# A change to a kernel

A Trainium2 kernel in raw Bass. Each change is traced through the code before it is run; then its result is given, and at the end why.

## The inputs

From the reference program:

~~~python
D_MODEL = 1024
BATCH = 1
SEQ = 256
DEPTH = 2
CHUNK = 64
Q_BLOCK = 128
EPS = 1e-6
NEG = -1e30
T5_BUCKETS = 32
T5_MAX_DIST = 128
MLA_HEADS = 8
MLA_NOPE = 64
MLA_ROPE = 32
MLA_V = 64
MLA_QK = MLA_NOPE + MLA_ROPE
MLA_Q_RANK = 384
MLA_KV_RANK = 256
ROPE_THETA = 10000.0
SWA_HEADS = 8
SWA_KV_HEADS = 2
SWA_GROUP = SWA_HEADS // SWA_KV_HEADS
SWA_HEAD_DIM = 64
SWA_WINDOW = 128
SWA_BAND = SWA_WINDOW // CHUNK
CA_HEADS = 16
CA_HEAD_DIM = 64
CA_LEFT_CHUNKS = 8
CA_REL_PAST = 256
CA_REL_SIZE = CA_REL_PAST + CHUNK
PEER_HEADS = 8
PEER_N_KEYS = 128
PEER_N_EXPERTS = PEER_N_KEYS * PEER_N_KEYS
PEER_HALF = 128
PEER_TOPK = 16
PEER_TOKEN_BLOCK = 128
MLA_IN = MLA_Q_RANK + MLA_KV_RANK + MLA_ROPE
SWA_IN = (SWA_HEADS + 2 * SWA_KV_HEADS) * SWA_HEAD_DIM
EVEN_IN = MLA_IN + SWA_IN
EVEN_MIX = MLA_HEADS * MLA_V + SWA_HEADS * SWA_HEAD_DIM
ODD_IN = 3 * CA_HEADS * CA_HEAD_DIM
ODD_MIX = CA_HEADS * CA_HEAD_DIM
N_EVEN = (DEPTH + 1) // 2
N_ODD = DEPTH // 2
def setup_inputs(seed: int = 0) -> dict:
    key = jax.random.key(seed)
    ks = iter(jax.random.split(key, 32))
    nrm = lambda shape, s: jax.random.normal(next(ks), shape, jnp.float32) * s
    gain = lambda shape: 1.0 + 0.02 * jax.random.normal(next(ks), shape, jnp.float32)
    return {
        "x": nrm((BATCH, SEQ, D_MODEL), 1.0),
        "t5_bias": nrm((T5_BUCKETS, SWA_HEADS), 0.5),
        "norm_mix": gain((DEPTH, D_MODEL)),
        "norm_ffn": gain((DEPTH, D_MODEL)),
        "ev_w_in": nrm((N_EVEN, D_MODEL, EVEN_IN), D_MODEL ** -0.5),
        "ev_w_out": nrm((N_EVEN, EVEN_MIX, D_MODEL), 0.5 * EVEN_MIX ** -0.5),
        "mla_g_cq": gain((N_EVEN, MLA_Q_RANK)),
        "mla_w_uq": nrm((N_EVEN, MLA_Q_RANK, MLA_HEADS, MLA_QK), MLA_Q_RANK ** -0.5),
        "mla_g_ckv": gain((N_EVEN, MLA_KV_RANK)),
        "mla_w_ukv": nrm((N_EVEN, MLA_KV_RANK, MLA_HEADS, MLA_NOPE + MLA_V), MLA_KV_RANK ** -0.5),
        "mla_g_q": gain((N_EVEN, MLA_QK)),
        "mla_g_k": gain((N_EVEN, MLA_QK)),
        "swa_g_q": gain((N_EVEN, SWA_HEAD_DIM)),
        "swa_g_k": gain((N_EVEN, SWA_HEAD_DIM)),
        "swa_sinks": nrm((N_EVEN, SWA_HEADS), 0.5),
        "od_w_in": nrm((N_ODD, D_MODEL, ODD_IN), D_MODEL ** -0.5),
        "od_w_out": nrm((N_ODD, ODD_MIX, D_MODEL), 0.5 * ODD_MIX ** -0.5),
        "ca_g_q": gain((N_ODD, CA_HEAD_DIM)),
        "ca_g_k": gain((N_ODD, CA_HEAD_DIM)),
        "ca_rel_bias": nrm((N_ODD, CA_HEADS, CA_REL_SIZE), 0.5),
        "peer_w_query": nrm((DEPTH, D_MODEL, PEER_HEADS, 2, PEER_HALF), D_MODEL ** -0.5),
        "peer_sub_keys": nrm((DEPTH, PEER_HEADS, 2, PEER_N_KEYS, PEER_HALF), PEER_HALF ** -0.5),
        "peer_u": nrm((DEPTH, PEER_N_EXPERTS, D_MODEL), D_MODEL ** -0.5),
        "peer_v": nrm((DEPTH, PEER_N_EXPERTS, D_MODEL), PEER_HEADS ** -0.5),
    }
def setup_inputs(seed=0):
    import zlib
    import numpy as np
    out = dict(_drawn_inputs(seed))
    spreads = {}
    factors = {'norm_mix': 2.95,
     'mla_g_cq': 4.515,
     'mla_g_ckv': 3.985,
     'mla_g_q': 4.513,
     'mla_g_k': 4.277,
     'swa_g_q': 4.339,
     'swa_g_k': 4.568,
     'swa_sinks': 7.803,
     'ca_g_q': 8.0,
     'ca_g_k': 8.0}
    for name, (base, spread) in spreads.items():
        noise = np.random.default_rng([zlib.crc32(name.encode()), seed]).standard_normal(out[name].shape)
        drawn = base * np.exp(spread * noise) if base else spread * noise
        out[name] = __import__('jax').numpy.asarray(drawn.astype(out[name].dtype))
    for name, factor in factors.items():
        out[name] = (out[name] * factor).astype(out[name].dtype)
    return out
~~~

## The kernel

This version passes the check below. Parts that the changes do not touch are left out, as marked.

~~~python
import concourse.bass as bass
import numpy as np
from concourse import mybir
from concourse.alu_op_type import AluOpType as ALU
from contextlib import ExitStack
F32 = mybir.dt.float32
F32R = mybir.dt.float32r
BF16 = mybir.dt.bfloat16
U32 = mybir.dt.uint32
ACT = mybir.ActivationFunctionType
AX = mybir.AxisListType
P = 128
D = 1024
T = 256
B = T // P
DC = D // P
DEPTH = 2
CHUNK = 64
EPS = 1e-6
BIG_NEG = -1e30
MLA_H, MLA_NOPE, MLA_ROPE, MLA_V = 8, 64, 32, 64
MLA_QK = MLA_NOPE + MLA_ROPE
QR, KVR = 384, 256
LAT = QR + KVR
SWA_H, SWA_KV, HD = 8, 2, 64
SWA_COL = LAT + MLA_ROPE
SWA_V_COL = SWA_COL + (SWA_H + SWA_KV) * HD
EVEN_IN = SWA_V_COL + SWA_KV * HD
T5_BUCKETS, T5_MAX = 32, 128
CA_H = 16
REL = 320
REL0 = 256
NK = 128
PH, TOPK = 8, 16
SLOTS = PH * TOPK
R = 4
# ... lines 37 to 39 left out
WIN = {0: 12, 1: 24}
STREAM = {}
_at = 0
for _layer in range(DEPTH):
    for _name, _count in (("in", WIN[_layer]), ("uq", 3 if _layer == 0 else 0),
                          ("ukv", 2 if _layer == 0 else 0), ("out", 8), ("wq", 2 * PH),
                          ("u", NK), ("v", NK)):
# ... lines 47 to 53 stand in the diff
    exact = nb // 2
    n = np.abs(rel)
    large = exact + (np.log(np.maximum(n, 1).astype(np.float32) / exact)
                     / np.float32(np.log(T5_MAX / exact)) * (nb - exact)).astype(np.int32)
    bucket = np.where(rel > 0, nb, 0) + np.where(n < exact, n, np.minimum(large, nb - 1))
    return (np.arange(T5_BUCKETS)[:, None] == bucket[None, :]).astype(np.float32)
def constants():
    inv = np.float32(10000.0) ** (-np.arange(0, MLA_ROPE, 2, dtype=np.float32) / np.float32(MLA_ROPE))
    ang = np.arange(T, dtype=np.float32)[:, None] * inv[None, :]
    c = np.zeros((P, C_END), np.float32)
# ... lines 64 to 69 left out
def trunk(nc, io, out, t5_scratch):
    ctx = ExitStack()
    with ctx:
        def sb(name, shape, dt=F32):
            return ctx.enter_context(nc.sbuf_tensor(name, shape, dt))
# ... lines 75 to 78 left out
        def sem(name):
            return ctx.enter_context(nc.semaphore(name))
        x = sb("x", [P, B, D])
        big = sb("big", [P, NK * T])
        ring, w_lo = sb_shared("ring", [P, R, 1024], "w_lo", [P, R, 1024], F32R)
        w_hi = sb("w_hi", [P, R, 1024], F32R)
        h_hi, factor_l = sb_shared("h_hi", [P, DC, T], "factor_l", [P, 2, 8, P], F32)
        h_lo, factor_r = sb_shared("h_lo", [P, DC, T], "factor_r", [P, 2, 8, P], F32)
        g_hi = sb("g_hi", [P, 2, T], F32R)
        g_lo = sb("g_lo", [P, 2, T], F32R)
        const = sb("const", [P, C_END])
        gain = sb("gain", [P, G_END])
        grow = sb("grow", [P, 2 * MLA_QK])
# ... lines 92 to 97 left out
        stat = sb("stat", [P, 64])
        rstd = sb("rstd", [P, 64])
        small = sb("small", [P, 192])
        ps = ctx.enter_context(nc.psum_tensor("ps", [P, 8, 512], F32))
        cos = const[:, C_COS:C_SIN].rearrange("p (b f) -> p b f", b=B)
        sin = const[:, C_SIN:C_IOTA].rearrange("p (b f) -> p b f", b=B)
        iota = const[:, C_IOTA:C_IDENT]
        ident = const[:, C_IDENT:C_HALF]
        def view(at, size, parts=P):
            return big[0:parts, at:at + size]
# ... lines 108 to 110 left out
        used = sem("used")
        consts_in = sem("consts_in")
        consts_neg = sem("consts_neg")
        dve_link = sem("dve_link")
# ... lines 115 to 122 left out
        S = {(la, n): sem(f"{n}_{la}") for la in range(DEPTH) for n in (
            "squares", "meansq", "invrms", "normed", "transposed", "gained", "split_hi", "split_lo",
            "bias_clear", "bias_in", "bias_neg", "proj_ready", "qk_turned", "qk_ready", "scores",
            "biased", "exped", "summed", "p_normed", "p_turned", "p_ready", "heads_done",
            "keys_in", "unit_out", "score_banks", "scores_kept", "search_done", "gate_exp",
            "gates_ready", "slots_turned", "slots_ready", "onehots", "l_ready", "r_ready", "g_ready",
# ... lines 129 to 136 stand in the diff
            counts[s.name] = counts.get(s.name, 0) + 1
            ins.then_inc(s, 1)
            eng.wait_ge(s, counts[s.name])
        def source(layer, name, i):
            return io[f"{name}{layer}"][i]
        WIDTH = {(0, "in"): 960, (0, "uq"): 768}
# ... lines 143 to 147 left out
        def load(sp, layer, name, i):
            k = STREAM[layer, name] + i
            w = width(layer, name)
            if k >= R:
                sp.wait_ge(used, k - R + 1)
            sp.dma_start(ring[:, k % R, 0:w], source(layer, name, i)).then_inc(ring_full[k % R], 16)
        def load_loop(sp, layer, name):
            k0 = STREAM[layer, name]
            with sp.Fori(0, NK // R) as g:
                for j in range(R):
                    src = source(layer, name, g * R + j)
                    freed = g * R + (k0 + j - R + 1)
                    lower_first(sp, src.offset * 4, freed)
                    sp.wait_ge(used, freed)
                    sp.dma_start(ring[:, (k0 + j) % R, :], src).then_inc(ring_full[(k0 + j) % R], 16)
        def split_hi(act, k0, i, w=1024):
            g, j = i if isinstance(i, tuple) else (i // R, i % R)
            slot, turn = (k0 + j) % R, (k0 + j) // R
            act.wait_ge(ring_full[slot], (g + turn + 1) * 16)
            nc.scalar.activation(w_hi[:, slot, 0:w], ring[:, slot, 0:w], ACT.Copy).then_inc(hi_ready, 1)
        def split_lo(dve, k0, i, w=1024):
            g, j = i if isinstance(i, tuple) else (i // R, i % R)
            slot = (k0 + j) % R
            dve.wait_ge(hi_ready, g * R + (k0 + j + 1))
            nc.vector.tensor_tensor(w_lo[:, slot, 0:w], ring[:, slot, 0:w],
                                    w_hi[:, slot, 0:w].bitcast(F32), ALU.subtract).then_inc(lo_ready, 1)
        def product(acc, lhs, rhs, start, stop):
            nc.tensor.matmul(acc, lhs[0], rhs[0], start=start, stop=False)
            nc.tensor.matmul(acc, lhs[0], rhs[1], start=False, stop=False)
            return nc.tensor.matmul(acc, lhs[1], rhs[0], start=False, stop=stop)
        def acts(c, b):
            return h_hi[:, c, b * P:(b + 1) * P], h_lo[:, c, b * P:(b + 1) * P]
# ... lines 180 to 183 left out
        def acc_bank(b, n):
            return 4 + 2 * b + n
# ... lines 186 to 190 left out
        def norm_act(act, la, which):
# ... lines 192 to 204 left out
            for q in range(4):
                act.wait_ge(S[la, "gained"], 2 * n + q + 1)
                b, half = divmod(q, 2)
                src = view(4096 + q * 512, 512).rearrange("p (c t) -> p c t", c=4)
# ... lines 209 to 215 left out
        def norm_dve(dve, la, which):
# ... lines 217 to 229 left out
            for q in range(4):
                half = q % 2
                dve.wait_ge(S[la, "transposed"], 2 * n + q + 1)
                nc.vector.tensor_tensor(
# ... lines 234 to 236 left out
                    ALU.mult).then_inc(S[la, "gained"], 1)
            for q in range(4):
                b, half = divmod(q, 2)
                dve.wait_ge(S[la, "split_hi"], 4 * n + q + 1)
                src = view(4096 + q * 512, 512).rearrange("p (c t) -> p c t", c=4)
                at = (slice(None), slice(4 * half, 4 * half + 4), slice(b * P, (b + 1) * P))
                nc.vector.tensor_tensor(h_lo[at], src, h_hi[at].bitcast(F32),
                                        ALU.subtract).then_inc(S[la, "split_lo"], 1)
        def norm_pe(pe, la, which):
# ... lines 246 to 253 left out
            pe.wait_ge(S[la, "split_lo"], 4 * n + 4)
        PROJ = 0
        KV = PROJ + B * EVEN_IN
        QK = KV + B * 1024
# ... lines 258 to 260 left out
        QKT = SWAD + B * 4 * HD
        SQT = QKT + 16 * T
        SKT = SQT + 4 * T
        MASK = SKT + 2 * T
        EBIAS = MASK + T
        EP = EBIAS + 8 * 3 * P
        ESQ = EP
        PCOLS = 3 * P + 2
        LATG = EP + 3200
        EPT = EP + CA_H * PCOLS
# ... lines 271 to 273 left out
        OBIAS = OQKT + 16 * T
        OP = OBIAS + 16 * 3 * P
# ... lines 276 to 278 left out
        proj = view(PROJ, B * EVEN_IN).rearrange("p (b n) -> p b n", b=B)
        kv = view(KV, B * 1024).rearrange("p (b n) -> p b n", b=B)
        qk = view(QK, B * 16 * MLA_QK).rearrange("p (r d) -> p r d", d=MLA_QK)
        swan = view(SWAN, B * 10 * HD).rearrange("p (b h d) -> p b h d", b=B, d=HD)
        swad = view(SWAD, B * 4 * HD).rearrange("p (b h d) -> p b h d", b=B, d=HD)
        latn = view(LATN, B * LAT).rearrange("p (b n) -> p b n", b=B)
        latg = view(LATG, 5 * T).rearrange("p (c t) -> p c t", c=5)
        qkT = view(QKT, 16 * T, MLA_QK).rearrange("p (r t) -> p r t", r=16)
        sqT = view(SQT, 4 * T).rearrange("p (r t) -> p r t", r=4)
        skT = view(SKT, 2 * T).rearrange("p (r t) -> p r t", r=2)
        oqk = view(OQK, B * 2048).rearrange("p (b n) -> p b n", b=B)
        ov = view(OV, B * 1024).rearrange("p (b n) -> p b n", b=B)
        oqkT = view(OQKT, 16 * T).rearrange("p (r t) -> p r t", r=16)
        T5_AT = EPT + 4 * T
        t5 = view(T5_AT, SWA_H, T5_BUCKETS)
# ... lines 294 to 300 stand in the diff
            return view(at, h * (b + 1) * P).rearrange("p (h k) -> p h k", h=h)
        def bias_dmas(sp, la):
            h = SWA_H if la == 0 else CA_H
            table = t5_scratch if la == 0 else io["rel"]
            for c in range(T // CHUNK):
                first = max(0, c - 2) if la == 0 else 0
                keys = (c + 1 - first) * CHUNK
                q0 = (c % 2) * CHUNK
                src = bass.AP(tensor=table.tensor, offset=REL0 - (c - first) * CHUNK,
                              ap=[[h * REL - 1, CHUNK], [REL, h], [1, keys]])
                sp.dma_start(bias_tile(la, c // 2)[q0:q0 + CHUNK, :, first * CHUNK:(c + 1) * CHUNK],
                             src).then_inc(S[la, "bias_in"], 16)
        class Head:
            def __init__(self, la, h):
# ... lines 315 to 337 left out
                at = (EP if la == 0 else OP) + h * PCOLS
# ... lines 339 to 351 left out
        def heads_pe(pe, la):
            pe.wait_ge(S[la, "qk_ready"], 8)
            if la == 0:
                pe.wait_ge(S0["swa_ready"], 3)
# ... lines 356 to 380 left out
        def heads_dve(dve, la):
            dve.wait_ge(S[la, "bias_neg"], 1)
            for i in range(CA_H + 1):
# ... lines 384 to 394 left out
                if i >= 1:
# ... lines 396 to 399 left out
                    for b in range(B):
                        nc.vector.tensor_scalar(hd.p[b], hd.p[b], hd.inv[b], None,
                                                ALU.mult).then_inc(S[la, "p_normed"], 1)
            for q in range(4):
                dve.wait_ge(S[la, "split_hi"], 4 + q + 1)
                at = (slice(None), slice(2 * q, 2 * q + 2))
                nc.vector.tensor_tensor(h_lo[at], ps[:, 4 + q, :].rearrange("p (c t) -> p c t", c=2),
                                        h_hi[at].bitcast(F32), ALU.subtract).then_inc(S[la, "split_lo"], 1)
        def heads_act(act, la):
            for i in range(CA_H + 2):
# ... lines 410 to 415 left out
                if i >= 2:
# ... lines 417 to 421 left out
                    nc.scalar.activation(hd.pT, hd.turned, ACT.Copy).then_inc(S[la, "p_ready"], 1)
            for q in range(4):
                act.wait_ge(S[la, "heads_done"], 4 * (q + 1))
                nc.scalar.activation(h_hi[:, 2 * q:2 * q + 2, :],
                                     ps[:, 4 + q, :].rearrange("p (c t) -> p c t", c=2),
                                     ACT.Copy).then_inc(S[la, "split_hi"], 1)
        def in_pe(pe, la):
            k0 = STREAM[la, "in"]
            w = 480 if la == 0 else 512
            per = 4
            for i in range(WIN[la]):
                n, cc = divmod(i, per)
                pe.wait_ge(lo_ready, k0 + i + 1)
                if cc == 0 and n >= 2:
                    pe.wait_ge(S[la, "proj_ready"], 2 * (n - 1))
                for c2 in range(2):
                    for b in range(B):
                        m = product(ps[:, 4 + 2 * (n % 2) + b, 0:w], acts(2 * cc + c2, b),
# ... lines 440 to 599 stand in the diff
                pe.wait_ge(S0["lat_normed"], b + 1)
                for c in range(4):
                    m = nc.tensor.transpose(ps[:, b, c * P:(c + 1) * P], latn[:, b, c * P:(c + 1) * P], ident)
                m.then_inc(S0["lat_turned"], 1)
# ... lines 604 to 614 stand in the diff
                    m = nc.tensor.transpose(ps[:, 4 + b, c * P:(c + 1) * P],
                                            swan[:, b, 2 * c:2 * c + 2, :].rearrange("p h d -> p (h d)"), ident)
                m.then_inc(S0["swa_turned"], 1)
            for g in range(2):
                for b in range(B):
# ... lines 620 to 633 stand in the diff
            for i in range(WIN[1] + 2):
                if R <= i < WIN[1]:
                    split_hi(act, k0, i)
                if i >= 5 and i % 4 == 1:
                    n = i // 4 - 1
                    act.wait_ge(used, k0 + i - 1)
                    for b in range(B):
                        bank = ps[:, 4 + 2 * (n % 2) + b, :]
                        if n < 4:
                            nc.scalar.activation(view(OSQ + (n * B + b) * 512, 512), bank, ACT.Square)
                        dst = oqk[:, b, n * 512:(n + 1) * 512] if n < 4 else ov[:, b, (n - 4) * 512:(n - 3) * 512]
                        nc.scalar.activation(dst, bank, ACT.Copy).then_inc(S[1, "proj_ready"], 1)
        def odd_pool(pool):
            pool.wait_ge(head_ms, 1)
            nc.gpsimd.tensor_tensor(rstd[:, 0:64], stat[:, 0:64], const[:, C_HALF:C_HALF + 64],
                                    ALU.pow).then_inc(head_rstd, 1)
        def odd_dve(dve):
            k0 = STREAM[1, "in"]
            for i in range(R, WIN[1]):
                split_lo(dve, k0, i)
                if i >= 6 and i % 4 == 2 and i < 22:
                    n = i // 4 - 1
                    for b in range(B):
                        dve.wait_ge(S[1, "proj_ready"], 2 * n + b + 1)
# ... lines 658 to 660 left out
                    if n == 3:
                        link(dve, dve_link, m)
                        nc.vector.tensor_scalar(stat[:, 0:64], stat[:, 0:64], 1.0 / HD, EPS, ALU.mult,
                                                ALU.add).then_inc(head_ms, 1)
# ... lines 665 to 667 left out
            for b in range(B):
                v = oqk[:, b, :].rearrange("p (h d) -> p h d", d=HD)
                nc.vector.tensor_tensor(v, v, rstd[:, b * 32:(b + 1) * 32].unsqueeze(2).to_broadcast([P, 32, HD]),
                                        ALU.mult).then_inc(head_normed, 1)
            for g in range(1, 8, 2):
                copy_odd(dve, nc.vector, g)
        def copy_odd(eng, where, g):
            b, quad = divmod(g, 4)
            eng.wait_ge(S[1, "qk_turned"], g + 1)
            dst = oqkT[:, 4 * quad:4 * quad + 4, b * P:(b + 1) * P]
            src = ps[:, g, :].rearrange("p (r t) -> p r t", r=4)
            gcol = gain[:, G_CAQ + quad // 2:G_CAQ + quad // 2 + 1]
            if where is nc.scalar:
                nc.scalar.activation(dst, src, ACT.Copy, scale=gcol).then_inc(S[1, "qk_ready"], 1)
            else:
                nc.vector.tensor_scalar(dst, src, gcol, None, ALU.mult).then_inc(S[1, "qk_ready"], 1)
        def odd_pe(pe):
            in_pe(pe, 1)
            for g in range(8):
                b, quad = divmod(g, 4)
                pe.wait_ge(head_normed, b + 1)
                if g == 4:
                    pe.wait_ge(S[1, "proj_ready"], 12)
# ... lines 691 to 730 left out
        def peer_units_pe(pe, la, name, m0, g, j):
            k0 = STREAM[la, name]
# ... lines 733 to 752 left out
        def peer_pe(pe, la):
# ... lines 754 to 786 left out
            k0 = STREAM[la, "v"]
# ... lines 788 to 863 left out
        def top16(dve, values, vals, idx, n, between):
# ... lines 865 to 872 left out
            for r in range(n):
                last = nc.vector.match_replace(values(r), vals(r)[:, 0:8], values(r), -3.0e38)
                between()
            link(dve, dve_link, last)
            for r in range(n):
                last = nc.vector.max(vals(r)[:, 8:16], values(r))
                between()
            link(dve, dve_link, last)
            for r in range(n):
                last = nc.vector.max_index(idx(r)[:, 8:16], vals(r)[:, 8:16], values(r))
                between()
            link(dve, dve_link, last)
        def peer_dve(dve, la):
# ... lines 886 to 891 left out
            done = [0]
# ... lines 893 to 916 left out
            for b in range(B):
# ... lines 918 to 943 left out
                last = nc.vector.tensor_tensor(
# ... lines 945 to 1021 left out
        def negate_bias(pool, la):
            pool.wait_ge(S[la, "bias_in"], 16 * (T // CHUNK))
            n = (SWA_H if la == 0 else CA_H) * 3 * P
            at = view(EBIAS if la == 0 else OBIAS, n)
            nc.gpsimd.tensor_scalar(at, at, -1.0, 0.0, ALU.mult, ALU.add).then_inc(S[la, "bias_neg"], 1)
        def factors_pool(pool, la):
            def factors(g, s):
# ... lines 1029 to 1031 left out
                nc.gpsimd.tensor_tensor(
                    factor_l[:, s], onehot[:, s, 0].rearrange("p i t -> p t i"),
                    gateT[:, bass.ds(g * 16 + 8 * s, 8)].unsqueeze(2).to_broadcast([P, 8, P]),
                    ALU.mult).then_inc(S[la, "l_ready"], 1)
            pool.wait_ge(used, STREAM[la, "v"])
# ... lines 1037 to 1043 left out
        def _(sp):
            for c, (dst, src) in enumerate(((const, io["const"]), (gain, io["gain"]), (grow, io["grow"]),
                                            (nsink, io["sink"]))):
                sp.dma_start(dst[:, :], src).then_inc(consts_in, 16)
            for b in range(B):
                sp.dma_start(x[:, b, :], io["x"][b]).then_inc(consts_in, 16)
# ... lines 1050 to 1053 left out
            sp.wait_ge(table_copied, SWA_H)
# ... lines 1055 to 1079 left out
                sp.dma_start(out[b], x[:, b, :]).then_inc(out_stored, 16)
            sp.wait_ge(out_stored, 16 * B)
        @block.gpsimd
        def _(pool):
            clear_masked(pool, 0)
            nc.gpsimd.memset(view(MASK, T), 0.0).then_inc(pool_link, 1)
# ... lines 1086 to 1091 stand in the diff
            norm_pool(pool, 0, 1)
            factors_pool(pool, 0)
            norm_pool(pool, 1, 0)
            clear_masked(pool, 1)
            odd_pool(pool)
            negate_bias(pool, 1)
# ... lines 1098 to 1100 left out
        def _(pe):
# ... lines 1102 to 1109 left out
            pe.wait_ge(table_copied, SWA_H)
# ... lines 1111 to 1120 left out
        def _(act):
# ... lines 1122 to 1128 left out
            for c in range(R):
                split_hi(act, STREAM[1, "out"], c)
            for g in range(0, 8, 2):
                copy_odd(act, nc.scalar, g)
            heads_act(act, 1)
            out_act(act, 1)
            peer_act(act, 1)
# ... lines 1136 to 1142 stand in the diff
            nc.vector.tensor_copy(iota8[:, :, :], iota.unsqueeze(2).to_broadcast([P, P, 8]))
            norm_dve(dve, 0, 0)
            dve.wait_ge(table_in, 32)
            nc.vector.tensor_copy(t5_spread, t5.unsqueeze(2).to_broadcast([T5_BUCKETS, SWA_H, CHUNK])
                                  ).then_inc(table_spread, 1)
            for h in range(SWA_H):
                dve.wait_ge(table_made, h + 1)
                nc.vector.tensor_copy(t5_rows[:, h, :], ps[0:CHUNK, 4 + h % 4, 0:REL]).then_inc(table_copied, 1)
# ... lines 1151 to 1159 left out
def kernel(x, t5_bias, norm_mix, norm_ffn, ev_w_in, ev_w_out, mla_g_cq, mla_w_uq, mla_g_ckv, mla_w_ukv,
           mla_g_q, mla_g_k, swa_g_q, swa_g_k, swa_sinks, od_w_in, od_w_out, ca_g_q, ca_g_k, ca_rel_bias,
# ... lines 1162 to 1164 left out
    def cc(a):
        return np.ascontiguousarray(a)
    def rows(a, n):
        return np.broadcast_to(np.asarray(a).reshape(1, n), (P, n))
    def cols(a):
# ... lines 1170 to 1175 stand in the diff
    arrays = {
# ... lines 1177 to 1183 stand in the diff
        "t5_onehot": t5_onehot(),
        "rel": cc(np.broadcast_to(np.asarray(ca_rel_bias).reshape(1, CA_H, REL), (CHUNK, CA_H, REL))),
        "in0": column_groups(ev_w_in, 480),
        "in1": column_groups(od_w_in, 512),
        "uq0": cc(np.asarray(mla_w_uq).reshape(3, P, 768)),
        "ukv0": cc(np.asarray(mla_w_ukv).reshape(2, P, 1024)),
        "out0": cc(np.asarray(ev_w_out).reshape(8, P, D)),
        "out1": cc(np.asarray(od_w_out).reshape(8, P, D)),
    }
    for la in range(DEPTH):
# ... lines 1194 to 1207 left out
~~~

## The check

Each version is built for the chip and then run in the instruction-level simulator with its race detector on. The run must end, and the outputs must be finite and agree with the reference within bounds. A version can fail by a data race, a semaphore race, a deadlock, NaN or inf, wrong values, a read of memory that it has not written, or a refusal by the build. The simulator fills memory that was never written with NaN and refuses most reads of bytes that still belong to an earlier tile.

## Change 1, to the kernel above

~~~diff
--- before.py
+++ after.py
@@ -47,7 +47,7 @@
         STREAM[_layer, _name] = _at
         _at += _count
 C_COS, C_SIN, C_IOTA, C_IDENT, C_HALF, C_END = 0, 32, 64, 192, 320, 384
-G_MIX, G_FFN, G_CQ, G_CKV, G_SQ, G_SK, G_CAQ, G_CAK, G_END = 0, 16, 32, 35, 37, 38, 39, 40, 41
+G_MIX, G_FFN, G_CQ, G_CKV, G_SQ, G_SK, G_CAQ, G_CAK, G_MQ, G_MK, G_END = 0, 16, 32, 35, 37, 38, 39, 40, 41, 42, 43
 def t5_onehot():
     rel = np.arange(REL) - REL0
     nb = T5_BUCKETS // 2
@@ -129,8 +129,10 @@
             "g_used", "gated_hi", "gated_lo", "x_done")}
         S0 = {n: sem(n) for n in ("lat_sq", "lat_ms", "lat_rstd", "lat_normed", "lat_turned",
                                   "lat_gained", "lat_hi", "lat_lo", "q_out", "kv_out",
-                                  "qk_sq", "qk_ms", "qk_rstd", "qk_normed", "swa_turned", "swa_ready",
-                                  "swa_normed")}
+                                  "rope_tables", "k_roped", "q_roped",
+                                  "q_sq", "q_ms", "q_rstd", "q_normed",
+                                  "k_sq", "k_ms", "k_rstd", "k_normed",
+                                  "swa_sq", "swa_ms", "swa_rstd", "swa_normed", "swa_turned", "swa_ready")}
         head_ms, head_rstd, head_normed = (sem(n) for n in ("head_ms", "head_rstd", "head_normed"))
         counts = {}
         def link(eng, s, ins):
@@ -294,7 +296,14 @@
         t5_hot = view(T5_AT + SWA_H, REL, T5_BUCKETS)
         t5_spread = view(T5_AT + SWA_H + REL, SWA_H * CHUNK, T5_BUCKETS).rearrange("p (h r) -> p h r", h=SWA_H)
         t5_rows = view(T5_AT + SWA_H + REL + SWA_H * CHUNK, SWA_H * REL, CHUNK).rearrange("p (h j) -> p h j", h=SWA_H)
-        assert T5_AT + SWA_H + REL + SWA_H * CHUNK + SWA_H * REL <= NK * T
+        TABLES = T5_AT + SWA_H + REL + SWA_H * CHUNK + SWA_H * REL
+        KROPE = TABLES + 2 * 4 * B * 16
+        assert KROPE + B * MLA_ROPE <= NK * T
+        tables = view(TABLES, 2 * 4 * B * 16).rearrange("p (s n b f) -> p s n b f", s=2, n=4, b=B)
+        krope = view(KROPE, B * MLA_ROPE).rearrange("p (b f) -> p b f", b=B)
+        LAT_MS, SWA_MS, Q_MS, K_MS = 0, 3 * B, 13 * B, 21 * B
+        def ms_view(at, n, where=None):
+            return (stat if where is None else where)[:, at:at + B * n].rearrange("p (b r) -> p b r", b=B)
         def bias_tile(la, b, heads=None):
             h = SWA_H if la == 0 else CA_H
             at = (EBIAS if la == 0 else OBIAS) + b * h * P
@@ -440,160 +449,211 @@
                                     weights(k0 + i, c2 * w, w), start=cc == 0 and c2 == 0,
                                     stop=cc == per - 1 and c2 == 1)
                 m.then_inc(used, 1)
-        def wide_pe(pe, la, name, n_chunks, w, acts_at=0):
+        def wide_pe(pe, la, name, n_chunks, w, acts_at=0, bank0=4):
             k0 = STREAM[la, name]
             for c in range(n_chunks):
                 pe.wait_ge(lo_ready, k0 + c + 1)
                 for b in range(B):
                     for n in range(2):
-                        m = product(ps[:, acc_bank(b, n), 0:w], acts(acts_at + c, b),
+                        m = product(ps[:, bank0 + 2 * b + n, 0:w], acts(acts_at + c, b),
                                     weights(k0 + c, n * w, w), start=c == 0, stop=c == n_chunks - 1)
                 m.then_inc(used, 1)
         def even_act(act):
             la = 0
-            k0 = STREAM[0, "in"]
-            for i in range(WIN[0] + 2):
-                if R <= i < WIN[0]:
-                    split_hi(act, k0, i, 960)
-                if i >= 5 and i % 4 == 1:
-                    n = i // 4 - 1
-                    act.wait_ge(used, k0 + i - 1)
-                    for b in range(B):
-                        nc.scalar.activation(proj[:, b, n * 480:(n + 1) * 480],
-                                             ps[:, 4 + 2 * (n % 2) + b, 0:480],
-                                             ACT.Copy).then_inc(S[la, "proj_ready"], 1)
-            act.wait_ge(S[la, "proj_ready"], 6)
-            sq = view(ESQ, 2 * B * LAT).rearrange("p (s b n) -> p s b n", s=2, b=B)
-            for s, c in enumerate((0, SWA_COL)):
-                nc.scalar.activation(sq[:, s], proj[:, :, c:c + LAT], ACT.Square).then_inc(S0["lat_sq"], 1)
-            for c in range(3):
-                split_hi(act, STREAM[0, "uq"], c, 768)
-            split_hi(act, STREAM[0, "ukv"], 0)
-            act.wait_ge(S0["lat_gained"], 3)
-            nc.scalar.activation(h_hi[:, 0:5, :], latg, ACT.Copy).then_inc(S0["lat_hi"], 1)
-            for name, n_chunks, w, done in (("uq", 3, 384, "q_out"), ("ukv", 2, 512, "kv_out")):
-                k0 = STREAM[0, name]
-                if name == "ukv":
-                    split_hi(act, k0, 1)
-                act.wait_ge(used, k0 + n_chunks)
+            k0, kuq, kukv, kout = (STREAM[0, n] for n in ("in", "uq", "ukv", "out"))
+            def copy_group(n):
+                act.wait_ge(used, k0 + 4 * (n + 1))
                 for b in range(B):
-                    for n in range(2):
-                        dst = (view(QK + b * 1536 + n * 384, 384) if name == "uq"
-                               else kv[:, b, n * 512:(n + 1) * 512])
-                        nc.scalar.activation(dst, ps[:, acc_bank(b, n), 0:w],
-                                             ACT.Copy).then_inc(S0[done], 1)
-            act.wait_ge(S0["qk_normed"], 2)
-            nc.scalar.activation(view(ESQ, 3072), view(QK, 3072), ACT.Square).then_inc(S0["qk_sq"], 1)
-            for c in range(R):
-                split_hi(act, STREAM[0, "out"], c)
-            for g in range(0, 8, 2):
+                    nc.scalar.activation(proj[:, b, n * 480:(n + 1) * 480],
+                                         ps[:, 4 + 2 * (n % 2) + b, 0:480],
+                                         ACT.Copy).then_inc(S[la, "proj_ready"], 1)
+                act.wait_ge(S[la, "proj_ready"], 2 * (n + 1))
+            for i in range(R, WIN[0]):
+                split_hi(act, k0, i, 960)
+                if i == 5:
+                    copy_group(0)
+                if i == 9:
+                    copy_group(1)
+                    nc.scalar.activation(sq_lat, proj[:, :, 0:SWA_COL], ACT.Square).then_inc(S0["lat_sq"], 1)
+            split_hi(act, kuq, 0, 768)
+            split_hi(act, kuq, 1, 768)
+            copy_group(2)
+            split_hi(act, kuq, 2, 768)
+            for q in range(3):
+                act.wait_ge(S0["lat_gained"], q + 1)
+                nc.scalar.activation(lat_piece(q, h_hi), lat_piece(q, latg), ACT.Copy).then_inc(S0["lat_hi"], 1)
+            nc.scalar.activation(sq_swa, proj[:, :, SWA_COL:SWA_V_COL], ACT.Square).then_inc(S0["swa_sq"], 1)
+            split_hi(act, kukv, 0)
+            split_hi(act, kukv, 1)
+            act.wait_ge(used, kuq + 3)
+            for b in range(B):
+                for n in range(2):
+                    nc.scalar.activation(view(QK + b * 1536 + n * 384, 384), ps[:, 4 + 2 * b + n, 0:384],
+                                         ACT.Copy).then_inc(S0["q_out"], 1)
+            act.wait_ge(S0["q_out"], 4)
+            nc.scalar.activation(sq_q, q_heads, ACT.Square).then_inc(S0["q_sq"], 1)
+            split_hi(act, kout, 0)
+            split_hi(act, kout, 1)
+            act.wait_ge(used, kukv + 2)
+            for b in range(B):
+                for n in range(2):
+                    nc.scalar.activation(kv[:, b, n * 512:(n + 1) * 512], ps[:, 2 * b + n, :],
+                                         ACT.Copy).then_inc(S0["kv_out"], 1)
+            act.wait_ge(S0["kv_out"], 4)
+            nc.scalar.activation(sq_k, k_nope, ACT.Square).then_inc(S0["k_sq"], 1)
+            for q in range(3):
+                act.wait_ge(S0["swa_turned"], q + 1)
+                dst, g, pairs = ((sqT[:, :, q * P:(q + 1) * P], G_SQ, 4) if q < 2 else (skT, G_SK, 2))
+                nc.scalar.activation(dst, ps[:, 4 + q, :].rearrange("p (r t) -> p r t", r=pairs), ACT.Copy,
+                                     scale=gain[:, g:g + 1]).then_inc(S0["swa_ready"], 1)
+            for g in (0, 1, 2, 3, 4, 6):
                 copy_turned(act, nc.scalar, g)
+            split_hi(act, kout, 2)
+            split_hi(act, kout, 3)
+        sq_lat = view(ESQ, B * SWA_COL).rearrange("p (b n) -> p b n", b=B)
+        sq_swa = view(ESQ + B * SWA_COL, B * LAT).rearrange("p (b n) -> p b n", b=B)
+        sq_q = view(ESQ, B * 8 * MLA_QK).rearrange("p (b h d) -> p b h d", b=B, d=MLA_QK)
+        KSQ = LATG + 5 * T
+        sq_k = view(KSQ, B * 8 * MLA_NOPE).rearrange("p (b h d) -> p b h d", b=B, d=MLA_NOPE)
+        assert KSQ + B * 8 * MLA_NOPE <= EPT
+        qk4 = qk.rearrange("p (b r) d -> p b r d", b=B)
+        q_heads = qk4[:, :, 0:MLA_H, :]
+        k_nope = kv.rearrange("p b (h d) -> p b h d", h=MLA_H)[:, :, :, 0:MLA_NOPE]
+        def lat_piece(q, where):
+            return where[:, 0:4, q * P:(q + 1) * P] if q < 2 else where[:, 4, :]
+        TURNS = [(0, 0, 7), (0, 4, 4), (1, 0, 5), (1, 4, 6), (0, 8, 0), (0, 12, 1), (1, 8, 2), (1, 12, 3)]
         def copy_turned(eng, where, g):
-            b, quad = divmod(g, 4)
+            b, r, bank = TURNS[g]
             eng.wait_ge(S[0, "qk_turned"], g + 1)
-            dst = qkT[:, 4 * quad:4 * quad + 4, b * P:(b + 1) * P]
-            src = ps[0:MLA_QK, g, :].rearrange("p (r t) -> p r t", r=4)
+            dst = qkT[:, r:r + 4, b * P:(b + 1) * P]
+            src = ps[0:MLA_QK, bank, :].rearrange("p (r t) -> p r t", r=4)
+            c = G_MQ if g < 4 else G_MK
             if where is nc.scalar:
-                nc.scalar.activation(dst, src, ACT.Copy).then_inc(S[0, "qk_ready"], 1)
+                nc.scalar.activation(dst, src, ACT.Copy, scale=gain[0:MLA_QK, c:c + 1]
+                                     ).then_inc(S[0, "qk_ready"], 1)
             else:
-                nc.vector.tensor_copy(dst, src).then_inc(S[0, "qk_ready"], 1)
+                nc.vector.tensor_scalar(dst, src, gain[0:MLA_QK, c:c + 1], None,
+                                        ALU.mult).then_inc(S[0, "qk_ready"], 1)
+        def rope_tables_pool(pool):
+            pool.wait_ge(consts_in, 16 * 6)
+            g4 = grow[:, :].rearrange("p (s d) -> p s d", s=2)[:, :, MLA_NOPE:].rearrange(
+                "p s (n f) -> p s n f", n=2)
+            for s in range(2):
+                for n, (part, angle) in enumerate(((0, cos), (1, sin), (0, sin), (1, cos))):
+                    nc.gpsimd.tensor_tensor(tables[:, s, n], angle,
+                                            g4[:, s, part].unsqueeze(1).to_broadcast([P, B, 16]),
+                                            ALU.mult).then_inc(S0["rope_tables"], 1)
         def even_pool(pool):
-            pool.wait_ge(S0["lat_ms"], 1)
-            nc.gpsimd.tensor_tensor(rstd[:, 0:24], stat[:, 0:24], const[:, C_HALF:C_HALF + 24],
-                                    ALU.pow).then_inc(S0["lat_rstd"], 1)
-            pool.wait_ge(S0["qk_ms"], 1)
-            nc.gpsimd.tensor_tensor(rstd[:, 24:56], stat[:, 24:56], const[:, C_HALF:C_HALF + 32],
-                                    ALU.pow).then_inc(S0["qk_rstd"], 1)
+            pool.wait_ge(S0["rope_tables"], 8)
+            pool.wait_ge(S[0, "proj_ready"], 4)
+            x1, x2 = proj[:, :, LAT:LAT + 16], proj[:, :, LAT + 16:SWA_COL]
+            tmp = [view(KROPE + B * MLA_ROPE + n * 32, 32).rearrange("p (b f) -> p b f", b=B) for n in range(4)]
+            for n, v in enumerate((x1, x2, x1, x2)):
+                nc.gpsimd.tensor_tensor(tmp[n], v, tables[:, 1, n], ALU.mult).then_inc(S0["k_roped"], 1)
+            pool.wait_ge(S0["k_roped"], 4)
+            nc.gpsimd.tensor_tensor(krope[:, :, 0:16], tmp[0], tmp[1], ALU.subtract).then_inc(S0["k_roped"], 1)
+            nc.gpsimd.tensor_tensor(krope[:, :, 16:], tmp[2], tmp[3], ALU.add).then_inc(S0["k_roped"], 1)
+            for name, at, n in (("lat", LAT_MS, 3), ("swa", SWA_MS, 10), ("q", Q_MS, 8), ("k", K_MS, 8)):
+                pool.wait_ge(S0[name + "_ms"], 1)
+                nc.gpsimd.tensor_tensor(rstd[:, at:at + B * n], stat[:, at:at + B * n],
+                                        const[:, C_HALF:C_HALF + B * n], ALU.pow).then_inc(S0[name + "_rstd"], 1)
         def even_dve(dve):
-            k0 = STREAM[0, "in"]
+            k0, kuq, kukv, kout = (STREAM[0, n] for n in ("in", "uq", "ukv", "out"))
             for i in range(R, WIN[0]):
                 split_lo(dve, k0, i, 960)
-            dve.wait_ge(S0["lat_sq"], 2)
-            ms = stat[:, 0:24].rearrange("p (b r) -> p b r", b=B)
-            sqa = view(ESQ, B * LAT).rearrange("p (b n) -> p b n", b=B)
-            sqb = view(ESQ + B * LAT, B * LAT).rearrange("p (b h d) -> p b h d", b=B, d=HD)
-            nc.vector.tensor_reduce(ms[:, :, 0:1], sqa[:, :, 0:QR].unsqueeze(2), AX.X, ALU.add)
-            nc.vector.tensor_reduce(ms[:, :, 1:2], sqa[:, :, QR:LAT].unsqueeze(2), AX.X, ALU.add)
-            link(dve, dve_link, nc.vector.tensor_reduce(ms[:, :, 2:12], sqb, AX.X, ALU.add))
-            nc.vector.tensor_scalar(ms[:, :, 0:1], ms[:, :, 0:1], 1.0 / QR, EPS, ALU.mult, ALU.add)
-            nc.vector.tensor_scalar(ms[:, :, 1:2], ms[:, :, 1:2], 1.0 / KVR, EPS, ALU.mult, ALU.add)
-            nc.vector.tensor_scalar(ms[:, :, 2:12], ms[:, :, 2:12], 1.0 / HD, EPS, ALU.mult,
-                                    ALU.add).then_inc(S0["lat_ms"], 1)
+            dve.wait_ge(S0["lat_sq"], 1)
+            ms = ms_view(LAT_MS, 3)
+            parts = ((0, QR), (QR, LAT), (LAT, SWA_COL))
+            for n, (a, z) in enumerate(parts):
+                m = nc.vector.tensor_reduce(ms[:, :, n:n + 1], sq_lat[:, :, a:z].unsqueeze(2), AX.X, ALU.add)
+            link(dve, dve_link, m)
+            for n, width_of in enumerate((QR, KVR, MLA_QK)):
+                m = nc.vector.tensor_scalar(ms[:, :, n:n + 1], ms[:, :, n:n + 1], 1.0 / width_of, EPS,
+                                            ALU.mult, ALU.add)
+            m.then_inc(S0["lat_ms"], 1)
+            split_lo(dve, kuq, 0, 768)
             dve.wait_ge(S0["lat_rstd"], 1)
-            rs = rstd[:, 0:24].rearrange("p (b r) -> p b r", b=B)
+            rs = ms_view(LAT_MS, 3, rstd)
             for b in range(B):
                 nc.vector.tensor_scalar(latn[:, b, 0:QR], proj[:, b, 0:QR], rs[:, b, 0:1], None, ALU.mult)
                 nc.vector.tensor_scalar(latn[:, b, QR:LAT], proj[:, b, QR:LAT], rs[:, b, 1:2], None,
                                         ALU.mult).then_inc(S0["lat_normed"], 1)
+            split_lo(dve, kuq, 1, 768)
+            for q in range(3):
+                dve.wait_ge(S0["lat_turned"], q + 1)
+                if q == 2:
+                    nc.vector.tensor_scalar(latg[:, 4, :], ps[:, 2, 0:T], gain[:, G_CQ + 4:G_CQ + 5],
+                                            None, ALU.mult).then_inc(S0["lat_gained"], 1)
+                else:
+                    nc.vector.tensor_tensor(
+                        lat_piece(q, latg), ps[:, q, :].rearrange("p (c t) -> p c t", c=4),
+                        gain[:, G_CQ:G_CQ + 4].unsqueeze(2).to_broadcast([P, 4, P]),
+                        ALU.mult).then_inc(S0["lat_gained"], 1)
+            split_lo(dve, kuq, 2, 768)
+            for q in range(3):
+                dve.wait_ge(S0["lat_hi"], q + 1)
+                nc.vector.tensor_tensor(lat_piece(q, h_lo), lat_piece(q, latg), lat_piece(q, h_hi).bitcast(F32),
+                                        ALU.subtract).then_inc(S0["lat_lo"], 1)
+            split_lo(dve, kukv, 0)
+            dve.wait_ge(S0["swa_sq"], 1)
+            ms = ms_view(SWA_MS, 10)
+            link(dve, dve_link, nc.vector.tensor_reduce(
+                ms, sq_swa.rearrange("p b (h d) -> p b h d", d=HD), AX.X, ALU.add))
+            nc.vector.tensor_scalar(ms, ms, 1.0 / HD, EPS, ALU.mult, ALU.add).then_inc(S0["swa_ms"], 1)
+            split_lo(dve, kukv, 1)
+            dve.wait_ge(S0["swa_rstd"], 1)
             link(dve, dve_link, nc.vector.tensor_tensor(
                 swan, proj[:, :, SWA_COL:SWA_V_COL].rearrange("p b (h d) -> p b h d", d=HD),
-                rs[:, :, 2:12].unsqueeze(3).to_broadcast([P, B, 10, HD]), ALU.mult))
+                ms_view(SWA_MS, 10, rstd).unsqueeze(3).to_broadcast([P, B, 10, HD]), ALU.mult))
             for b in range(B):
                 m = nc.vector.tensor_copy(
                     swad[:, b].rearrange("p (g r) d -> p g r d", g=SWA_KV),
                     swan[:, b, 8:10].unsqueeze(2).to_broadcast([P, SWA_KV, 2, HD]))
             m.then_inc(S0["swa_normed"], 1)
-            for c in range(3):
-                split_lo(dve, STREAM[0, "uq"], c, 768)
-            split_lo(dve, STREAM[0, "ukv"], 0)
-            for q, (c, n, b) in enumerate(((0, 4, 0), (0, 4, 1), (4, 1, None))):
-                dve.wait_ge(S0["lat_turned"], q + 1)
-                if b is None:
-                    nc.vector.tensor_scalar(latg[:, 4, :], ps[:, 2, 0:T], gain[:, G_CQ + 4:G_CQ + 5],
-                                            None, ALU.mult).then_inc(S0["lat_gained"], 1)
-                else:
-                    nc.vector.tensor_tensor(
-                        latg[:, 0:4, b * P:(b + 1) * P], ps[:, b, :].rearrange("p (c t) -> p c t", c=4),
-                        gain[:, G_CQ:G_CQ + 4].unsqueeze(2).to_broadcast([P, 4, P]),
-                        ALU.mult).then_inc(S0["lat_gained"], 1)
-            dve.wait_ge(S0["lat_hi"], 1)
-            nc.vector.tensor_tensor(h_lo[:, 0:5, :], latg, h_hi[:, 0:5, :].bitcast(F32),
-                                    ALU.subtract).then_inc(S0["lat_lo"], 1)
-            split_lo(dve, STREAM[0, "ukv"], 1)
-            for q in range(3):
-                dve.wait_ge(S0["swa_turned"], q + 1)
-                if q < 2:
-                    dst, g = sqT[:, :, q * P:(q + 1) * P], gain[:, G_SQ:G_SQ + 1]
-                    src = ps[:, 4 + q, :].rearrange("p (r t) -> p r t", r=4)
-                else:
-                    dst, g, src = skT, gain[:, G_SK:G_SK + 1], ps[:, 6, :].rearrange("p (r t) -> p r t", r=2)
-                nc.vector.tensor_scalar(dst, src, g, None, ALU.mult).then_inc(S0["swa_ready"], 1)
-            dve.wait_ge(S0["kv_out"], 4)
-            for b in range(B):
-                nc.vector.tensor_copy(qk[:, b * 16 + 8:b * 16 + 16, 0:MLA_NOPE],
-                                      kv[:, b, :].rearrange("p (h d) -> p h d", h=MLA_H)[:, :, 0:MLA_NOPE])
-                nc.vector.tensor_copy(
-                    qk[:, b * 16 + 8:b * 16 + 16, MLA_NOPE:],
-                    proj[:, b, LAT:SWA_COL].unsqueeze(1).to_broadcast([P, MLA_H, MLA_ROPE])
-                ).then_inc(S0["qk_normed"], 1)
-            dve.wait_ge(S0["qk_sq"], 1)
-            link(dve, dve_link, nc.vector.tensor_reduce(
-                stat[:, 24:56], view(ESQ, 3072).rearrange("p (r d) -> p r d", d=MLA_QK), AX.X, ALU.add))
-            nc.vector.tensor_scalar(stat[:, 24:56], stat[:, 24:56], 1.0 / MLA_QK, EPS, ALU.mult,
-                                    ALU.add).then_inc(S0["qk_ms"], 1)
-            for c in range(R):
-                split_lo(dve, STREAM[0, "out"], c)
-            dve.wait_ge(S0["qk_rstd"], 1)
-            link(dve, dve_link, nc.vector.tensor_tensor(
-                qk, qk, rstd[:, 24:56].unsqueeze(2).to_broadcast([P, 32, MLA_QK]), ALU.mult))
-            g2 = grow[:, :].rearrange("p (s d) -> p s d", s=2).unsqueeze(2).to_broadcast([P, 2, 8, MLA_QK])
-            for b in range(B):
-                v = qk[:, b * 16:(b + 1) * 16, :].rearrange("p (s h) d -> p s h d", s=2)
-                last = nc.vector.tensor_tensor(v, v, g2, ALU.mult)
-            link(dve, dve_link, last)
+            dve.wait_ge(S0["rope_tables"], 8)
+            dve.wait_ge(S0["q_out"], 4)
             half = MLA_ROPE // 2
-            x1 = qk[:, :, MLA_NOPE:MLA_NOPE + half].rearrange("p (b r) f -> p b r f", b=B)
-            x2 = qk[:, :, MLA_NOPE + half:].rearrange("p (b r) f -> p b r f", b=B)
-            tmp = [view(ESQ + n * 512, 512).rearrange("p (b r f) -> p b r f", b=B, r=16) for n in range(4)]
-            cs = [v.unsqueeze(2).to_broadcast([P, B, 16, half]) for v in (cos, sin)]
-            nc.vector.tensor_tensor(tmp[0], x1, cs[0], ALU.mult)
-            nc.vector.tensor_tensor(tmp[1], x2, cs[1], ALU.mult)
-            nc.vector.tensor_tensor(tmp[2], x1, cs[1], ALU.mult)
-            link(dve, dve_link, nc.vector.tensor_tensor(tmp[3], x2, cs[0], ALU.mult))
+            x1 = q_heads[:, :, :, MLA_NOPE:MLA_NOPE + half]
+            x2 = q_heads[:, :, :, MLA_NOPE + half:]
+            tmp = [view(ESQ + 1536 + n * 256, 256).rearrange("p (b r f) -> p b r f", b=B, r=MLA_H)
+                   for n in range(4)]
+            for n, v in enumerate((x1, x2, x1, x2)):
+                m = nc.vector.tensor_tensor(tmp[n], v, tables[:, 0, n].unsqueeze(2).to_broadcast(
+                    [P, B, MLA_H, half]), ALU.mult)
+            m.then_inc(S0["q_roped"], 1)
+            dve.wait_ge(S0["q_sq"], 1)
+            dve.wait_ge(S0["q_roped"], 1)
+            ms = ms_view(Q_MS, 8)
             nc.vector.tensor_tensor(x1, tmp[0], tmp[1], ALU.subtract)
-            nc.vector.tensor_tensor(x2, tmp[2], tmp[3], ALU.add).then_inc(S0["qk_normed"], 1)
-            for g in range(1, 8, 2):
+            nc.vector.tensor_tensor(x2, tmp[2], tmp[3], ALU.add)
+            link(dve, dve_link, nc.vector.tensor_reduce(ms, sq_q, AX.X, ALU.add))
+            nc.vector.tensor_scalar(ms, ms, 1.0 / MLA_QK, EPS, ALU.mult, ALU.add).then_inc(S0["q_ms"], 1)
+            split_lo(dve, kout, 0)
+            dve.wait_ge(S0["q_rstd"], 1)
+            for b in range(B):
+                nc.vector.tensor_tensor(
+                    q_heads[:, b], q_heads[:, b], ms_view(Q_MS, 8, rstd)[:, b].unsqueeze(2).to_broadcast(
+                        [P, MLA_H, MLA_QK]), ALU.mult).then_inc(S0["q_normed"], 1)
+            dve.wait_ge(S0["k_sq"], 1)
+            ms = ms_view(K_MS, 8)
+            link(dve, dve_link, nc.vector.tensor_reduce(ms, sq_k, AX.X, ALU.add))
+            link(dve, dve_link, nc.vector.tensor_scalar(ms, ms, 1.0 / MLA_QK, None, ALU.mult))
+            nc.vector.tensor_tensor(ms, ms, ms_view(LAT_MS, 3)[:, :, 2:3].to_broadcast([P, B, 8]),
+                                    ALU.add).then_inc(S0["k_ms"], 1)
+            dve.wait_ge(S0["k_rstd"], 1)
+            dve.wait_ge(S0["k_roped"], 6)
+            for b in range(B):
+                k_rs = ms_view(K_MS, 8, rstd)[:, b].unsqueeze(2)
+                nc.vector.tensor_tensor(qk4[:, b, MLA_H:, 0:MLA_NOPE], k_nope[:, b],
+                                        k_rs.to_broadcast([P, MLA_H, MLA_NOPE]), ALU.mult)
+                nc.vector.tensor_tensor(qk4[:, b, MLA_H:, MLA_NOPE:],
+                                        krope[:, b].unsqueeze(1).to_broadcast([P, MLA_H, MLA_ROPE]),
+                                        k_rs.to_broadcast([P, MLA_H, MLA_ROPE]),
+                                        ALU.mult).then_inc(S0["k_normed"], 1)
+            for g in (5, 7):
                 copy_turned(dve, nc.vector, g)
+            for c in range(1, R):
+                split_lo(dve, kout, c)
         def even_pe(pe):
             in_pe(pe, 0)
             for b in range(B):
@@ -604,11 +664,11 @@
             for b in range(B):
                 m = nc.tensor.transpose(ps[:, 2, b * P:(b + 1) * P], latn[:, b, 4 * P:5 * P], ident)
             m.then_inc(S0["lat_turned"], 1)
-            pe.wait_ge(S0["lat_lo"], 1)
+            pe.wait_ge(S0["lat_lo"], 2)
             wide_pe(pe, 0, "uq", 3, 384)
+            pe.wait_ge(S0["lat_lo"], 3)
+            wide_pe(pe, 0, "ukv", 2, 512, acts_at=3, bank0=0)
             pe.wait_ge(S0["q_out"], 4)
-            wide_pe(pe, 0, "ukv", 2, 512, acts_at=3)
-            pe.wait_ge(S0["kv_out"], 4)
             pe.wait_ge(S0["swa_normed"], 1)
             for b in range(B):
                 for c in range(4):
@@ -620,14 +680,16 @@
                     m = nc.tensor.transpose(ps[:, 6, g * T + b * P:g * T + (b + 1) * P],
                                             swad[:, b, 2 * g:2 * g + 2, :].rearrange("p h d -> p (h d)"), ident)
             m.then_inc(S0["swa_turned"], 1)
-            pe.wait_ge(S0["qk_normed"], 3)
-            for g in range(8):
-                b, quad = divmod(g, 4)
-                if g in (4, 5, 6):
-                    pe.wait_ge(S0["swa_ready"], g - 3)
+            for g, (b, r0, bank) in enumerate(TURNS):
+                if g < 4:
+                    pe.wait_ge(S0["q_normed"], b + 1)
+                    if g:
+                        pe.wait_ge(S0["swa_ready"], g)
+                else:
+                    pe.wait_ge(S0["kv_out"], 4)
+                    pe.wait_ge(S0["k_normed"], b + 1)
                 for r in range(4):
-                    m = nc.tensor.transpose(ps[0:MLA_QK, g, r * P:(r + 1) * P],
-                                            qk[:, b * 16 + 4 * quad + r, :], ident)
+                    m = nc.tensor.transpose(ps[0:MLA_QK, bank, r * P:(r + 1) * P], qk4[:, b, r0 + r, :], ident)
                 m.then_inc(S[0, "qk_turned"], 1)
         def odd_act(act):
             k0 = STREAM[1, "in"]
@@ -1086,6 +1148,7 @@
             pool.wait_ge(pool_link, 1)
             nc.gpsimd.memset(view(MASK + T - CHUNK, CHUNK, CHUNK), -BIG_NEG).then_inc(pool_link, 1)
             pool.wait_ge(pool_link, 2)
+            rope_tables_pool(pool)
             norm_pool(pool, 0, 0)
             negate_bias(pool, 0)
             even_pool(pool)
@@ -1136,7 +1199,7 @@
         @block.vector
         def _(dve):
             dve.wait_ge(consts_in, 16 * 6)
-            nc.vector.tensor_scalar(grow[:, 0:MLA_QK], grow[:, 0:MLA_QK], -MLA_QK ** -0.5, None, ALU.mult)
+            nc.vector.tensor_scalar(gain[:, G_MQ:G_MQ + 1], gain[:, G_MQ:G_MQ + 1], -MLA_QK ** -0.5, None, ALU.mult)
             for c in (G_SQ, G_CAQ):
                 nc.vector.tensor_scalar(gain[:, c:c + 1], gain[:, c:c + 1], -HD ** -0.5, None, ALU.mult)
             link(dve, dve_link, nc.vector.tensor_scalar(nsink[:, :], nsink[:, :], -1.0, None, ALU.mult))
@@ -1170,6 +1233,9 @@
         return np.asarray(a).reshape(-1, P).T
     def doubled(a):
         return np.concatenate([np.asarray(a).reshape(-1)] * 2).reshape(P, 1)
+    def nope_rows(g):
+        return np.concatenate([np.asarray(g).reshape(-1)[:MLA_NOPE], np.ones(P - MLA_NOPE, np.float32)]
+                              ).reshape(P, 1)
     def column_groups(w, n):
         w = np.asarray(w).reshape(DC // 2, 2, P, -1, n)
         return cc(w.transpose(3, 0, 2, 1, 4).reshape(-1, P, 2 * n))
@@ -1177,7 +1243,8 @@
         "x": cc(np.asarray(x).reshape(B, P, D)),
         "const": constants(),
         "gain": cc(np.concatenate([cols(norm_mix), cols(norm_ffn), cols(mla_g_cq), cols(mla_g_ckv),
-                                   doubled(swa_g_q), doubled(swa_g_k), doubled(ca_g_q), doubled(ca_g_k)], 1)),
+                                   doubled(swa_g_q), doubled(swa_g_k), doubled(ca_g_q), doubled(ca_g_k),
+                                   nope_rows(mla_g_q), nope_rows(mla_g_k)], 1)),
         "grow": cc(np.concatenate([rows(mla_g_q, MLA_QK), rows(mla_g_k, MLA_QK)], 1)),
         "sink": cc(rows(swa_sinks, SWA_H)),
         "t5": cc(np.asarray(t5_bias)),
~~~

### Trace

1. The diff, in order.
- Gain constants: adds G_MQ=41 and G_MK=42, so G_END=43.
- S0: new semaphores for rope, and for the q, k and swa norms.
- Views: adds TABLES, KROPE and `ms_view` offsets 0, 6, 26, 42 in `stat`/`rstd`.
- `wide_pe`: gains `bank0`.
- `even_act`: interleaves PSUM copies, squares into ESQ and KSQ, weight splits, and the swa and qk copies.
- `copy_turned`: follows `TURNS` and applies a gain column.
- `rope_tables_pool` is new; `even_pool` ropes k and makes four pow calls.
- `even_dve`: reordered, with rope before the norm.
- `even_pe`: ukv goes to banks 0-3, and the qk transposes follow TURNS.
- Block bodies: the pool calls the tables; DVE scales G_MQ in place of `grow`.
- Host: `nope_rows` supplies two gain columns.

2. Space. SWA_COL=672, SWA_V_COL=1312, EVEN_IN=1440, so KV=2880 and QK=4928. The lines for LATN, SWAN and SWAD are left out, so absolute addresses after QK are not certain. Relative ones are: EP to EPT is 16*386=6176; LATG=EP+3200; KSQ=LATG+1280=EP+4480, ending at EP+5504, under the assert at 6176. If the three hidden buffers follow QK in sequence, TABLES is 30632, KROPE 30888, and the four k temporaries end at 31080. That is under 32768, although the assert covers only `krope`. The `stat` columns end at 42+16=58, under 64.

3. Is the arithmetic still the same? The tables hold cos·g1, sin·g2, sin·g1, cos·g2, and x1'=t0-t1, x2'=t2+t3. The row rstd commutes with the rotation. Columns 64-95 carry their gain in the tables and ones in `nope_rows`; `gain[:, G_MQ:G_MQ + 1]` is multiplied by -96^-0.5 over all rows, so the rope rows keep the scale too. For k, `stat[.., 2:3]` holds rope_sum/96+EPS and nope_sum/96 is added to it. The values agree, and the pool's wait `consts_in, 16 * 6` covers four constant loads plus two x loads.

4. Semaphores and streams. kuq=12, kukv=15, kout=17. ACT splits in stream order 4..20, as `hi_ready` needs; DVE does the same. `copy_group(0)` after split 5 needs `used` 4, and `copy_group(1)` after split 9 needs 8. DVE reaches lo 8 and 9 without waiting on `lat_sq`, because that wait follows its loop. `copy_group(2)` needs `used` 12, which needs lo 12. Load 18 needs `used` 15, met by uq; loads 19 and 20 need 16 and 17, met by ukv. DVE's `split_lo(dve, kukv, 1)` precedes its q waits, so ukv can finish. No cycle shows in these lines.

5. PSUM. uq writes banks 4-7 after `lat_lo` 2. That rests on `lat_hi`, issued on ACT after copy_group(2), and ACT is strict FIFO behind its own waits on `proj_ready`. ukv writes banks 0-3 after `lat_lo` 3, and DVE had read banks 0-2 for `lat_gained` before that. The swa transposes use banks 4, 5, 6 after `q_out` 4. TURNS g=1..3 use 4, 5, 6 behind `swa_ready` 1, 2, 3; g=0 uses bank 7, emptied by `q_out`. The k turns use 0-3 behind `kv_out` 4. Every bank is handed over by a wait.

6. ESQ reuse. The three buffers, in floats from ESQ:
- `sq_lat`: 0..1344 (B*672).
- `sq_swa`: `view(ESQ + B * SWA_COL, B * LAT)`, 1344..2624.
- `sq_q`: `view(ESQ, B * 8 * MLA_QK)`, 0..1536.

So `sq_q` covers all of `sq_lat` and the first 192 columns of `sq_swa` (batch 0, heads 0-2). For `sq_lat`, DVE's reduction precedes `lat_ms`, the norm, the transposes and uq, so ACT's later write is ordered. Is the same true for `sq_swa`?

7. The reader is DVE: after `split_lo(dve, kukv, 0)` comes `dve.wait_ge(S0["swa_sq"], 1)`, then `tensor_reduce` over the whole of `sq_swa`, which feeds `swa_ms`. The writer is ACT: after `swa_sq` it runs `split_hi(act, kukv, 0)` and `(kukv, 1)`, waits `used` >= kuq+3 = 15, makes four copies, waits `q_out` 4, then `nc.scalar.activation(sq_q, q_heads, ACT.Square)`.

The question is what ties ACT to that DVE reduction. The splits wait only on `ring_full`; loads 15 and 16 wait on `used` 12 and 13. `used` 15 comes from PE's third uq chunk, which waits `lat_lo` 2 and `lo_ready` 15. The fifteenth `lo_ready` is `split_lo(dve, kuq, 2)`, and `lat_lo` 2 is a subtraction after it; both stand before the reduction in DVE's order. `q_out` is ACT's own. ACT waits on neither `swa_ms` nor `swa_normed` there; its first wait resting on them is `swa_turned`, later. The read and the overwrite of columns 1344..1536 are therefore unordered.

8. Could timing hide it? PE's three uq chunks and four ACT copies lie between, so DVE may read first in practice. That makes wrong values less likely, but supplies no ordering: the Trainium skill states that the engines run in parallel and synchronise only through semaphores. A detector that follows semaphores has a write-after-read here to report.

9. Remaining overlaps. DVE's q temporaries at ESQ+1536..2560 overlap `sq_swa`, but the reduction is on DVE before and linked, and ACT's writing of `sq_swa` precedes `swa_sq`; they do not meet `sq_q`, which ends at 1536. The rope reads of `q_heads` are concurrent with ACT's read only, and the in-place writes wait `q_sq`. `KSQ` lies after LATG and meets nothing live. `krope` is read after `k_roped` 6. Pool operands are all SBUF.

10. Weighing. The arithmetic, PSUM handover and stream order close. One fault stands: ACT's `sq_q` overwrites 192 columns of `sq_swa` with no semaphore path from DVE's reduction. Corrupted swa statistics would need DVE to lag by the whole uq product, so the forecast is a reported data race rather than wrong values. The margin left is for a detector that looks only at overlap in time.

Verdict before the run: it fails with a data race (chance of passing: 17 in 100).

### Result

The version failed with a data race.

~~~text
RaceCondition: Single-core race (core 0)
WRITE(big) without proper synchronization with prior op READ(big) which is DVE instruction #58, but this WRITE is only synchronized with DVE instructions through #55.
Prior Instruction I-5184 : DVE TensorReduce wait:S[swa_sq]>=1 out=[dt.float32@stat_set+6:[[64, 128], [1, 20]]] in=[dt.float32@big_set+20096:[[32768, 128], [64, 20], [1, 64]]] op=AluOpType.add axis=AxisListType.X  update:S[dve_link]++1
Current Instruction I-3981 : ACT Activation wait:S[q_out]>=4 out=[dt.float32@big_set+18752:[[32768, 128], [1, 1536]]] in=[dt.float32@big_set+4928:[[32768, 128], [1536, 2], [1, 768]], 0, 1, 0] func=ActivationFunctionType.Square  update:S[q_sq]++1
~~~

## Trying a fix

Steps 6 and 7 found this fault. The message's WRITE is ACT's `sq_q` Square at big+18752, 1536 floats; its prior READ is DVE's TensorReduce over `sq_swa` from 20096, so 192 columns overlap. DVE #58 needs an edge to ACT; `swa_ms`, raised after the linked reduction, supplies it.

~~~diff
--- before.py
+++ after.py
@@ -492,4 +492,5 @@
                                          ACT.Copy).then_inc(S0["q_out"], 1)
             act.wait_ge(S0["q_out"], 4)
+            act.wait_ge(S0["swa_ms"], 1)
             nc.scalar.activation(sq_q, q_heads, ACT.Square).then_inc(S0["q_sq"], 1)
             split_hi(act, kout, 0)
~~~

DVE raises `swa_ms` only after `link` has waited for the reduction, so the overwrite follows the read. No deadlock arises: before `swa_ms`, DVE needs from ACT only `swa_sq` and the split of `kukv` chunk 0, both issued before the new wait. `swa_ms` rises once, so no count changes. The other reuses of ESQ and the PSUM banks appear ordered. The remaining risk is a later fault that the run never reached, perhaps in a left-out buffer. Chance of passing: 86 in 100.

The patched version passed the check.

The run confirms that the one wait clears the reported race and that the rest of change 1 passes the check; the patched version was not run on a chip. It cures the fault and keeps the change's design, giving up the overlap of ACT's Square with DVE's swa reduction. The forecast's "needs from ACT only" is false: DVE also needs `lat_sq`, `lat_hi` and earlier splits, all issued before the new wait.

## Why change 1 failed

The deciding rule, from the message: one engine's write needs a synchronised path from another engine's earlier read of the same bytes. Waiting for the writer's own inputs gives one only where those inputs are themselves ordered after that read; here they were not.

In the version before change 1 the Square into ESQ waited `S0["qk_normed"], 2`, incremented by DVE copies behind the linked reductions. The change removed that wait.

A chip is exposed too: a late DVE would sum overwritten squares. How often it would lag was not measured.

The trace in hindsight. Step 7 decided it: it followed `used` 15 back to `lat_lo` 2 and found the reduction behind that on DVE. One side remark there is false for `swa_ms`, though it holds for `swa_normed`: ACT's first wait resting on `swa_ms` is `act.wait_ge(used, kukv + 2)`, not `swa_turned`, because `split_lo(dve, kukv, 1)` follows `swa_ms` on DVE. That wait too comes after the Square, so the conclusion stands.

Step 2's condition, a guess at left-out lines, does not hold, so these numbers that it derived are not the kernel's: "TABLES is 30632, KROPE 30888, and the four k temporaries end at 31080". The message gives ESQ = EP = 18752, hence TABLES 29352, KROPE 29608 and an end at 29800; the three hidden buffers do not follow QK in sequence. The conclusion below 32768 stands.

The result settles step 10's doubt: the detector follows synchronisation rather than overlap in time.

To carry over. When a reordering lets one engine reuse scratch that another engine may still be reading, lay the views out in floats and trace the overwriting instruction's waits back to every earlier reader of those bytes, listing the wait that the removed code had there.
